# A change to a kernel

A Trainium2 kernel in Tile. Each change is traced through the code before it is run; then its result is given, and at the end why.

## The inputs

From the reference program:

~~~python
D_MODEL = 4096
BATCH = 1
SEQ = 256
DEPTH = 1
MIX_WIDTH = D_MODEL
ML_HEADS = 8
ML_DV = MIX_WIDTH // 2 // ML_HEADS
ML_DQK = ML_DV // 2
ML_WIDTH = ML_HEADS * ML_DV
ML_QK_WIDTH = ML_HEADS * ML_DQK
ML_CHUNK = 64
ML_CONV = 4
NSA_HEADS = 16
NSA_HD = (MIX_WIDTH - ML_WIDTH) // NSA_HEADS
NSA_GROUPS = 4
NSA_HPG = NSA_HEADS // NSA_GROUPS
NSA_WIDTH = NSA_HEADS * NSA_HD
NSA_KV_WIDTH = NSA_GROUPS * NSA_HD
CMP_STRIDE = 16
CMP_LEN = 2 * CMP_STRIDE
CMP_HIDDEN = 2 * NSA_HD
SEL_LEN = 64
SEL_TOPK = 16
SEL_QBLOCK = 64
WIN = 512
WIN_QBLOCK = 128
N_BRANCH = 3
REL_BUCKETS = 32
REL_MAX_DIST = 128
PLE_DIM = 256
EPS = 1e-6
NEG_INF = -1e30
FORCE_SCORE = 1e4
IN_SPLITS = (ML_QK_WIDTH, ML_QK_WIDTH, ML_WIDTH, ML_WIDTH, ML_WIDTH, ML_HEADS, ML_HEADS,
             NSA_WIDTH, NSA_KV_WIDTH, NSA_KV_WIDTH, NSA_KV_WIDTH, NSA_KV_WIDTH,
             NSA_KV_WIDTH, NSA_KV_WIDTH, NSA_HEADS * N_BRANCH, NSA_WIDTH)
IN_WIDTH = sum(IN_SPLITS)
_drawn_inputs = setup_inputs
def setup_inputs(seed: int = 0) -> dict:
    key = jax.random.key(seed)
    ks = jax.random.split(key, 20)
    L = DEPTH
    def nrm(k, shape, s):
        return s * jax.random.normal(k, shape, jnp.float32)
    return {
        'x': nrm(ks[0], (BATCH, SEQ, D_MODEL), 1.0),
        'p': nrm(ks[1], (DEPTH, BATCH, SEQ, PLE_DIM), 1.0),
        'norm_w': 1.0 + nrm(ks[2], (L, D_MODEL), 0.05),
        'w_in': nrm(ks[3], (L, D_MODEL, IN_WIDTH), D_MODEL ** -0.5),
        'ml_conv_w': nrm(ks[4], (L, ML_CONV, 2 * ML_QK_WIDTH), ML_CONV ** -0.5),
        'ml_i_bias': nrm(ks[5], (L, ML_HEADS), 0.1),
        'ml_f_bias': 3.0 + nrm(ks[6], (L, ML_HEADS), 0.5),
        'ml_head_norm_w': 1.0 + nrm(ks[7], (L, ML_HEADS, ML_DV), 0.05),
        'nsa_q_norm_w': 1.0 + nrm(ks[8], (L, NSA_HD), 0.05),
        'nsa_k_norm_w': 1.0 + nrm(ks[9], (L, N_BRANCH, NSA_HD), 0.05),
        'cmp_pe_k': nrm(ks[10], (L, CMP_LEN, NSA_HD), 0.1),
        'cmp_pe_v': nrm(ks[11], (L, CMP_LEN, NSA_HD), 0.1),
        'cmp_k_w1': nrm(ks[12], (L, CMP_LEN * NSA_HD, CMP_HIDDEN), (CMP_LEN * NSA_HD) ** -0.5),
        'cmp_k_w2': nrm(ks[13], (L, CMP_HIDDEN, NSA_HD), CMP_HIDDEN ** -0.5),
        'cmp_v_w1': nrm(ks[14], (L, CMP_LEN * NSA_HD, CMP_HIDDEN), (CMP_LEN * NSA_HD) ** -0.5),
        'cmp_v_w2': nrm(ks[15], (L, CMP_HIDDEN, NSA_HD), CMP_HIDDEN ** -0.5),
        'rel_bias': nrm(ks[16], (REL_BUCKETS, NSA_HEADS), 0.5),
        'w_out': nrm(ks[17], (L, MIX_WIDTH, D_MODEL), MIX_WIDTH ** -0.5),
        'ple_proj': nrm(ks[18], (L, PLE_DIM, D_MODEL), PLE_DIM ** -0.5),
        'ple_gate': nrm(ks[19], (L, D_MODEL, D_MODEL), D_MODEL ** -0.5),
    }
def setup_inputs(seed=0):
    import zlib
    import numpy as np
    out = dict(_drawn_inputs(seed))
    spreads = {}
    factors = {'ml_i_bias': 64.0,
     'ml_head_norm_w': 5.669,
     'nsa_q_norm_w': 8.0,
     'nsa_k_norm_w': 8.0,
     'cmp_pe_k': 8.0,
     'cmp_pe_v': 5.381,
     'rel_bias': 6.063}
    for name, (base, spread) in spreads.items():
        noise = np.random.default_rng([zlib.crc32(name.encode()), seed]).standard_normal(out[name].shape)
        drawn = base * np.exp(spread * noise) if base else spread * noise
        out[name] = __import__('jax').numpy.asarray(drawn.astype(out[name].dtype))
    for name, factor in factors.items():
        out[name] = (out[name] * factor).astype(out[name].dtype)
    return out
~~~

## The kernel

This version passes the check below.

~~~python
from collections import deque
from contextlib import ExitStack
import numpy as np
import concourse.bass as bass
import concourse.tile as tile
from concourse import mybir
from concourse._compat import with_exitstack
from concourse.masks import make_identity
F32 = mybir.dt.float32
F32R = mybir.dt.float32r
AF = mybir.ActivationFunctionType
OP = mybir.AluOpType
AX = mybir.AxisListType
S = 256
D = 4096
EPS = 1e-6
NEG = -1e30
NCMP = 15
HD = 128
COLS = {"kc": 10256, "vc": 10768, "ks": 11280, "vs": 11792, "kw": 12304, "vw": 12816}
COLS.update({f"nz{i}": 13376 + 512 * i for i in range(4)})
COLS.update({f"nq{i}": 8208 + 512 * i for i in range(4)})
COLS.update({f"mq{i}": 512 * i for i in range(2)})
COLS.update({f"mk{i}": 1024 + 512 * i for i in range(2)})
COLS.update({f"mv{i}": 2048 + 512 * i for i in range(4)})
COLS.update({f"mo{i}": 4096 + 512 * i for i in range(4)})
COLS.update({f"mz{i}": 6144 + 512 * i for i in range(4)})
ORDER = ["kc", "vc", "small", "ks", "kw", "vs", "vw",
         "nz0", "nq0", "nz1", "mz0", "nq1", "nz2", "mz1", "nq2", "nz3", "mz2", "nq3", "mz3",
         "mq0", "mk0", "mv0", "mv1", "mq1", "mk1", "mv2", "mv3", "mo0", "mo1", "mo2", "mo3"]
WIDE = [n for n in ORDER if n != "small"]
LOOK = 2
XN = (14, 17, 20, 23)
RAWB = 5
@with_exitstack
def hymba_block(ctx: ExitStack, tc: tile.TileContext, a, out: bass.AP):
    nc = tc.nc
    MM = nc.tensor.matmul
    cp = ctx.enter_context(tc.tile_pool(name="consts", bufs=1))
    wk = ctx.enter_context(tc.tile_pool(name="work", bufs=1))
    psp = ctx.enter_context(tc.tile_pool(name="psum", bufs=1, space=bass.MemoryType.PSUM))
    drp = ctx.enter_context(tc.tile_pool(name="dram", bufs=1, space=bass.MemoryType.DRAM))
    ctx.enter_context(tc.manual_schedule())
    def side(i, shape):
        return psp.tile(shape, F32, tag=f"sd{i}", name=f"sd{i}")
    def utile(shape):
        return wk.tile(shape, F32, tag="u", name="u", bufs=3)
    def sqtile(shape):
        return wk.tile(shape, F32, tag="sq", name="sq")
    def stile(shape):
        return wk.tile(shape, F32, tag="s", name="s", bufs=3)
    def pttile(shape):
        return wk.tile(shape, F32, tag="pt", name="pt", bufs=2)
    def small(shape, tag, bufs=2):
        return wk.tile(shape, F32, tag=tag, name=tag, bufs=bufs)
    def const(name, shape):
        t = cp.tile(shape, F32, name=name + "_c")
        nc.gpsimd.dma_start(t, a[name])
        return t
    nw = cp.tile([128, 32], F32, name="nw")
    nc.scalar.dma_start(nw, a["nw"])
    warm = utile([128, 512])
    nc.vector.memset(warm, 0.0)
    nc.scalar.activation(warm[:, 0:1], warm[:, 1:2], AF.Copy)
    wps = side(3, [128, 512])
    for _ in range(3):
        MM(wps, warm[:, 128:256], warm, start=True, stop=True)
    idn = cp.tile([128, 128], F32, name="idn")
    make_identity(nc, idn)
    epst = cp.tile([128, 1], F32, name="epst")
    nc.gpsimd.memset(epst, EPS)
    ones = cp.tile([8, 128], F32, name="ones")
    nc.gpsimd.memset(ones, 1.0)
    rel33 = cp.tile([33, 16], F32, name="rel33")
    nc.gpsimd.memset(rel33, NEG)
    nc.gpsimd.dma_start(rel33[0:32, :], a["rel"])
    oh = sqtile([33, 864])
    nc.gpsimd.dma_start(oh, a["onehot"])
    qnw = const("qnw", [128, 1])
    knw = const("knw", [128, 3])
    pe = const("pe", [128, 2, 32])
    gb = const("gbias", [8, 2])
    mask01 = const("mask01", [128, 2, NCMP])
    future = const("future", [128, 128])
    fold = const("fold", [128, 64])
    cwt = const("convw", [128, 16, 4])
    hnw = const("hnw", [128, 16])
    w2 = const("w2", [128, 4, 128])
    rt = cp.tile([128, 2], F32, name="rt")
    cw = cp.tile([128, 3], F32, name="cw")
    biasc = cp.tile([128, 23, 16], F32, name="biasc")
    nc.gpsimd.memset(biasc[:, 15:23], NEG)
    gi = cp.tile([128, 2, 64], F32, name="gi")
    sg = cp.tile([128, 2, 48], F32, name="sg")
    kct = cp.tile([128, 4, NCMP], F32, name="kct")
    vcmp = cp.tile([128, 4, 128], F32, name="vcmp")
    mrow = cp.tile([8, 256], F32, name="mrow")
    gt = cp.tile([128, 3, 8], F32, name="gt")
    em = cp.tile([128, 2, 8], F32, name="em")
    hss = cp.tile([128, 2, 8], F32, name="hss")
    rr = cp.tile([128, 2, 8], F32, name="rr")
    rext_d = drp.tile([16, 128, 384], F32, name="rext_d")
    fifo, urgent = deque(), deque()
    done = set()
    def step():
        for queue in (urgent, fifo):
            while queue:
                try:
                    next(queue[0])
                    return True
                except StopIteration:
                    queue.popleft()
        return False
    def require(flag):
        n = 0
        while flag not in done:
            n += 1
            assert step() and n < 10000, flag
    def rsqrt(dst, src, n):
        nc.scalar.activation(dst, src, AF.Sqrt, scale=1.0 / n, bias=epst[0:dst.shape[0]])
        nc.vector.reciprocal(dst, dst)
    def scaled(dst, ps, t, eng):
        if eng:
            nc.scalar.activation(dst, ps, AF.Copy, scale=rt[:, t:t + 1])
        else:
            nc.vector.tensor_scalar(dst, ps, rt[:, t:t + 1], None, op0=OP.mult)
    nat = [None] * 4
    def t_rms():
        ssq = small([128, 2, 4], "ssq")
        for j in range(4):
            while f"xn{j}" not in done:
                yield
            for t in range(2):
                nc.scalar.activation(nat[j][:, t], nat[j][:, t], AF.Square, accum_out=ssq[:, t, j:j + 1])
                yield
        ss = small([128, 2], "ss")
        nc.vector.tensor_reduce(ss, ssq, axis=AX.X, op=OP.add)
        yield
        rsqrt(rt, ss, D)
        yield
    def t_tables():
        nc.vector.tensor_scalar(cw, knw, qnw[:, 0:1], HD ** -0.5, op0=OP.mult, op1=OP.mult)
        p0 = side(0, [16, 384])
        MM(p0, rel33, oh[:, 0:384], start=True, stop=True)
        p1 = side(1, [128, 15, 16])
        for c in range(15):
            i0 = 384 + 128 - 16 * c - 31 + 255
            MM(p1[:, c, :], oh[:, i0:i0 + 128], rel33, start=True, stop=True)
            if c % 5 == 4:
                yield
        rext = stile([16, 384])
        nc.vector.tensor_copy(rext, p0)
        nc.gpsimd.dma_start(rext_d, rext[:, None, :].to_broadcast([16, 128, 384]))
        nc.vector.tensor_copy(biasc[:, 0:15], p1)
        yield
    def evac_u(ps, flag):
        u = utile([128, 2, 512])
        scaled(u[:, 0], ps[0], 0, True)
        scaled(u[:, 1], ps[1], 1, False)
        done.add(flag)
        return u
    def transposed(u, t):
        p = side(t, [128, 4, 128])
        for i in range(4):
            nc.tensor.transpose(p[:, i, :], u[:, t, i * 128:(i + 1) * 128], idn)
        return p
    held = {}
    def t_c(ps, flag, kv):
        u = evac_u(ps, flag)
        yield
        ct = wk.tile([128, 4, 256], F32, tag="qt", name="ct", bufs=2)
        held[f"c{kv}"] = ct
        pp = [transposed(u, 0), transposed(u, 1)]
        yield
        nc.scalar.activation(ct[:, :, 0:128], pp[0], AF.Copy)
        nc.vector.tensor_copy(ct[:, :, 128:256], pp[1])
        yield
    xq = [None] * 4
    def t_xp():
        for q in range(4):
            raw = utile([128, 8, 120])
            for kv in range(2):
                o = 16 * (q // 2)
                v = held[f"c{kv}"][:, :, o:o + 240].rearrange("p g (b l) -> p g b l", l=16)
                l0 = 8 * (q % 2)
                for g in range(4):
                    nc.vector.tensor_tensor(
                        raw[:, :, kv * 60 + g * 15:kv * 60 + (g + 1) * 15].rearrange("p l b -> p b l"),
                        v[:, g, :, l0:l0 + 8],
                        pe[:, kv, None, 8 * q:8 * q + 8].to_broadcast([128, 15, 8]), op=OP.add)
                yield
            xq[q] = wk.tile([128, 2, 8, 120], F32R, tag=f"nat{q}", name=f"xq{q}")
            nc.scalar.activation(xq[q][:, 0], raw, AF.Copy)
            nc.vector.tensor_sub(xq[q][:, 1], raw, xq[q][:, 0])
            done.add(f"xq{q}")
            yield
    def t_small(ps, flag):
        st = stile([128, 256])
        nc.vector.tensor_copy(st, ps[0][:, 0:256])
        done.add(flag)
        yield
        p = side(0, [128, 2, 64])
        for t in range(2):
            MM(p[:, t, :], st[:, t * 128:(t + 1) * 128], fold, start=True, stop=True)
        yield
        for t in range(2):
            scaled(gi[:, t], p[:, t], t, t == 0)
        yield
        nc.scalar.activation(sg, gi[:, :, 16:64], AF.Sigmoid)
        yield
        p = side(0, [8, 2, 256])
        for t in range(2):
            for k in range(2):
                nc.tensor.transpose(p[:, k, t * 128:(t + 1) * 128], gi[:, t, 8 * k:8 * k + 8], idn)
        yield
        rows = sqtile([8, 4, 256])
        li, xf, na, ft = (rows[:, k] for k in range(4))
        nc.scalar.activation(li, p[:, 0], AF.Identity, bias=gb[:, 0:1])
        nc.scalar.activation(xf, p[:, 1], AF.Identity, bias=gb[:, 1:2])
        nc.vector.scalar_tensor_tensor(na, xf, -1.0, xf, op0=OP.mult, op1=OP.min)
        nc.vector.tensor_scalar_min(xf, xf, 0.0)
        yield
        nc.scalar.activation(na, na, AF.Exp)
        nc.scalar.activation(na, na, AF.Ln, bias=1.0)
        yield
        nc.vector.tensor_sub(xf, xf, na)
        for t in range(2):
            c = slice(t * 128, (t + 1) * 128)
            nc.vector.tensor_tensor_scan(ft[:, c], ones, xf[:, c], 0.0, OP.mult, OP.add)
        yield
        nc.vector.tensor_sub(li, li, ft)
        nc.vector.tensor_tensor_scan(mrow[:, 0:128], li[:, 0:128], li[:, 0:128], 0.0, OP.max, OP.max)
        c0 = small([8, 1], "c0", 1)
        nc.vector.tensor_add(c0, ft[:, 127:128], mrow[:, 127:128])
        nc.vector.tensor_tensor_scan(mrow[:, 128:256], li[:, 128:256], li[:, 128:256], c0, OP.max, OP.max)
        yield
        gx = na[:, 0:128]
        nc.vector.tensor_scalar(gx, li[:, 0:128], ft[:, 127:128], None, op0=OP.add)
        nc.vector.tensor_add(ft, ft, mrow)
        yield
        p = side(1, [128, 5, 8])
        for i, src in enumerate((li[:, 0:128], gx, li[:, 128:256], ft[:, 0:128], ft[:, 128:256])):
            nc.tensor.transpose(p[:, i, :], src, idn[0:8, 0:8])
        yield
        nc.vector.tensor_copy(gt, p[:, 0:3, :])
        nc.scalar.activation(em, p[:, 3:5, :], AF.Exp, scale=-1.0)
        yield
    def normed(u):
        sq = sqtile([128, 8, 128])
        v = u.rearrange("p t (h d) -> p (t h) d", d=128)
        nc.scalar.activation(sq, v, AF.Square)
        yield
        ss = small([128, 8], "ss8")
        nc.vector.tensor_reduce(ss, sq, axis=AX.X, op=OP.add)
        yield
        nc.scalar.activation(ss, ss, AF.Sqrt, scale=1.0 / HD, bias=epst)
        yield
        nc.vector.reciprocal(ss, ss)
        nc.vector.tensor_tensor(v, v, ss[:, :, None].to_broadcast([128, 8, 128]), op=OP.mult)
        yield
    def t_k(ps, flag, br):
        u = evac_u(ps, flag)
        yield
        if br == 0:
            held["kT"] = wk.tile([128, 4, 2, 256], F32, tag="a", name="kT")
        kt = held["kT"]
        yield from normed(u)
        pp = [transposed(u, 0), transposed(u, 1)]
        yield
        nc.scalar.activation(kt[:, :, br, 0:128], pp[0], AF.Copy, scale=cw[:, br + 1:br + 2])
        nc.vector.tensor_scalar(kt[:, :, br, 128:256], pp[1], cw[:, br + 1:br + 2], None, op0=OP.mult)
        yield
    def t_v(ps, flag, br):
        if br == 0:
            held["v"] = wk.tile([128, 2, 2, 512], F32, tag="b", name="vsw")
        for t in range(2):
            scaled(held["v"][:, t, br], ps[t], t, t == 0)
        done.add(flag)
        yield
    def t_cmp(ps):
        hs = pttile([120, 512])
        nc.scalar.activation(hs, ps, AF.Silu)
        hp = sqtile([128, 2, 4, 128])
        nc.gpsimd.memset(hp, 0.0)
        yield
        p = side(0, [128, 4, 120])
        for c in range(4):
            nc.tensor.transpose(p[:, c, :], hs[:, c * 128:(c + 1) * 128], idn[0:120, 0:120])
        yield
        hk = stile([128, 2, 60])
        nc.vector.tensor_copy(hk, p[:, 0:2, 0:60])
        for h in range(4):
            for c in range(2):
                nc.vector.tensor_copy(hp[:, c, :, 32 * h:32 * h + NCMP],
                                      p[:, 2 + c, 60:120].rearrange("p (g b) -> p g b", b=NCMP))
            if h % 2:
                yield
        pk = side(1, [60, 128])
        pv = side(2, [128, 4, 128])
        for c in range(2):
            MM(pk, hk[:, c, :], w2[:, c, :], start=(c == 0), stop=(c == 1))
        for g in range(4):
            for c in range(2):
                MM(pv[:, g, :], hp[:, c, g, :], w2[:, 2 + c, :], start=(c == 0), stop=(c == 1))
        yield
        ss = small([128, 1], "ss1")
        kn = stile([60, 128])
        nc.scalar.activation(kn, pk, AF.Square, accum_out=ss[0:60])
        nc.scalar.activation(vcmp, pv, AF.Copy)
        yield
        rsqrt(ss[0:60], ss[0:60], HD)
        kn = stile([60, 128])
        nc.scalar.activation(kn, pk, AF.Copy, scale=ss[0:60, 0:1])
        yield
        p = side(3, [128, 60])
        nc.tensor.transpose(p, kn, idn[0:60, 0:60])
        yield
        nc.vector.tensor_scalar(kct, p.rearrange("p (g b) -> p g b", b=NCMP), cw[:, 0:1], None, op0=OP.mult)
        yield
    def t_nz(ps, flag, i):
        j = 2 + i // 2
        if i % 2 == 0:
            nat[j] = wk.tile([128, 2, 1024], F32, tag=f"nat{j}", name=f"y{j}")
        c = (i % 2) * 512
        for t in range(2):
            nc.scalar.activation(nat[j][:, t, c:c + 512], ps[t], AF.Silu, scale=rt[:, t:t + 1])
        done.add(flag)
        yield
    def t_nq(ps, flag, g):
        u = evac_u(ps, flag)
        yield
        yield from normed(u)
        pp = [transposed(u, 0), transposed(u, 1)]
        yield
        qt = wk.tile([128, 4, 256], F32, tag="qt", name="qt", bufs=2)
        nc.scalar.activation(qt[:, :, 0:128], pp[0], AF.Copy)
        nc.vector.tensor_copy(qt[:, :, 128:256], pp[1])
        tb = {}
        def load_tb(h):
            tb[h] = wk.tile([128, 256], F32, tag="tb", name="tb", bufs=3)
            nc.gpsimd.dma_start(tb[h], bass.AP(tensor=rext_d.tensor,
                                               offset=rext_d.offset + (4 * g + h) * 128 * 384 + 127,
                                               ap=[[383, 128], [1, 256]]))
        for h in range(2):
            load_tb(h)
        yield
        pc = side(0, [128, 8, NCMP])
        for t in range(2):
            for h in range(4):
                MM(pc[:, 4 * t + h, :], qt[:, h, t * 128:(t + 1) * 128], kct[:, g, :], start=True, stop=True)
        yield
        sc = small([128, 8, 32], "sc", 1)
        nc.gpsimd.memset(sc, 0.0)
        scv = sc[:, :, 0:NCMP]
        for t in range(2):
            nc.vector.tensor_tensor(scv[:, 4 * t:4 * t + 4], pc[:, 4 * t:4 * t + 4],
                                    biasc[:, 8 - 8 * t:23 - 8 * t, 4 * g:4 * g + 4].rearrange("p c h -> p h c"), op=OP.add)
        m8 = small([128, 8], "mx8")
        nc.vector.tensor_reduce(m8, scv, axis=AX.X, op=OP.max)
        nc.vector.tensor_tensor(scv, scv, m8[:, :, None].to_broadcast([128, 8, NCMP]), op=OP.subtract)
        yield
        nc.scalar.activation(scv, scv, AF.Exp)
        yield
        sm = small([128, 8], "sm8")
        nc.vector.tensor_reduce(sm, scv, axis=AX.X, op=OP.add)
        nc.vector.reciprocal(sm, sm)
        sg4 = sg.rearrange("p t (h b) -> p t h b", b=3)
        nc.vector.tensor_tensor(sm.rearrange("p (t h) -> p t h", t=2), sm.rearrange("p (t h) -> p t h", t=2),
                                sg4[:, :, 4 * g:4 * g + 4, 0], op=OP.mult)
        nc.vector.tensor_tensor(scv, scv, sm[:, :, None].to_broadcast([128, 8, NCMP]), op=OP.mult)
        for t in range(2):
            nc.vector.tensor_tensor(scv[:, 4 * t:4 * t + 4], scv[:, 4 * t:4 * t + 4],
                                    mask01[:, t, None, :].to_broadcast([128, 4, NCMP]), op=OP.mult)
        yield
        pp = side(1, [128, 2, 128])
        for t in range(2):
            nc.tensor.transpose(pp[:, t, :], sc[:, 4 * t:4 * t + 4, :].rearrange("p h c -> p (h c)"), idn)
        yield
        pct = small([128, 2, 128], "pct", 1)
        nc.vector.tensor_copy(pct, pp)
        o = [side(2, [128, 4, 128]), side(3, [128, 4, 128])]
        kt, v = held["kT"], held["v"]
        units = [(h, t) for h in range(4) for t in range(2)]
        sb, mx, sums, ptb, psd = {}, {}, {}, {}, {}
        def scores(i):
            h, t = units[i]
            n = 128 * (t + 1)
            psd[i] = side(0, [128, 2, n])
            MM(psd[i], qt[:, h, t * 128:(t + 1) * 128], kt[:, g, :, 0:n], start=True, stop=True)
            if t == 0 and h + 2 < 4:
                load_tb(h + 2)
        def bias_max(i):
            h, t = units[i]
            n = 128 * (t + 1)
            sb[i] = stile([128, 2, n])
            bias = tb[h] if t else tb[h][:, 128:256]
            nc.vector.tensor_tensor(sb[i], psd[i], bias[:, None, :].to_broadcast([128, 2, n]), op=OP.add)
            mx[i] = small([128, 2], "mx2", 3)
            nc.vector.tensor_reduce(mx[i], sb[i], axis=AX.X, op=OP.max, negate=True)
        def expo(i):
            sums[i] = small([128, 2], "sm2", 3)
            for b in range(2):
                nc.scalar.activation(sb[i][:, b], sb[i][:, b], AF.Exp, bias=mx[i][:, b:b + 1],
                                     accum_out=sums[i][:, b:b + 1])
        def coef(i):
            h, t = units[i]
            nc.vector.reciprocal(sums[i], sums[i])
            nc.vector.tensor_mul(sums[i], sums[i], sg4[:, t, 4 * g + h, 1:3])
        def scale(i):
            for b in range(2):
                nc.scalar.activation(sb[i][:, b], sb[i][:, b], AF.Copy, scale=sums[i][:, b:b + 1])
        def trans(i):
            h, t = units[i]
            psd[i] = side(1, [128, 2, t + 1, 128])
            for b in range(2):
                for s in range(t + 1):
                    nc.tensor.transpose(psd[i][:, b, s, :], sb[i][:, b, s * 128:(s + 1) * 128], idn)
        def copy_pt(i):
            h, t = units[i]
            ptb[i] = pttile([128, 2, t + 1, 128])
            nc.vector.tensor_copy(ptb[i], psd[i])
        def pv(i):
            h, t = units[i]
            MM(o[t][:, h, :], pct[32 * h:32 * h + NCMP, t, :], vcmp[32 * h:32 * h + NCMP, g, :],
               start=True, stop=False)
            for b in range(2):
                for s in range(t + 1):
                    MM(o[t][:, h, :], ptb[i][:, b, s, :], v[:, s, b, g * 128:(g + 1) * 128],
                       start=False, stop=(b == 1 and s == t))
        def at(f, i):
            if 0 <= i < 8:
                f(i)
        for i in range(11):
            at(scores, i)
            at(scale, i - 2)
            at(expo, i - 1)
            at(copy_pt, i - 3)
            yield
            at(coef, i - 1)
            at(bias_max, i)
            at(trans, i - 2)
            at(pv, i - 3)
            yield
        y = nat[2 + g // 2]
        for t in range(2):
            yc = y[:, t, (g % 2) * 512:(g % 2) * 512 + 512]
            nc.vector.tensor_tensor(yc, o[t].rearrange("p h d -> p (h d)"), yc, op=OP.mult)
        yield
    def t_mqk(ps, flag, k, j):
        u = evac_u(ps, flag)
        yield
        pp = [transposed(u, 0), transposed(u, 1)]
        c = utile([128, 4, 259])
        nc.gpsimd.memset(c[:, :, 0:3], 0.0)
        yield
        nc.scalar.activation(c[:, :, 3:131], pp[0], AF.Copy)
        nc.vector.tensor_copy(c[:, :, 131:259], pp[1])
        yield
        acc = sqtile([128, 4, 256])
        for h in range(4):
            w = cwt[:, 8 * k + 4 * j + h]
            nc.vector.tensor_scalar(acc[:, h], c[:, h, 0:256], w[:, 0:1], None, op0=OP.mult)
            for i in range(1, 4):
                nc.vector.scalar_tensor_tensor(acc[:, h], c[:, h, i:i + 256], w[:, i:i + 1], acc[:, h],
                                               op0=OP.mult, op1=OP.add)
            yield
        r = wk.tile([128, 4, 256], F32, tag="qt", name="mqk", bufs=2)
        nc.scalar.activation(r, acc, AF.Silu)
        held[f"m{k}"] = r
        yield
    def t_mv(ps, flag, j):
        if j % 2 == 0:
            held["mv"] = wk.tile([128, 2, 4, 257], F32, tag="b", name="mv")
            nc.gpsimd.memset(held["mv"][:, :, :, 256:257], 1.0)
        for t in range(2):
            scaled(held["mv"][:, t, 2 * (j % 2):2 * (j % 2) + 2, 0:256],
                   ps[t].rearrange("p (h d) -> p h d", d=256), t, t == 0)
        done.add(flag)
        yield
    def t_mlstm(j):
        q, k, v = held["m0"], held["m1"], held["mv"]
        for hl in range(4):
            h = 4 * j + hl
            mb = side(0, [128, 2, 128])
            MM(mb.rearrange("p a b -> p (a b)"), idn[0:8, h:h + 1].to_broadcast([8, 128]), mrow, start=True, stop=True)
            ps = side(1, [128, 3, 128])
            MM(ps[:, 0:2, :].rearrange("p a b -> p (a b)"), k[:, hl, 0:128], q[:, hl, :], start=True, stop=True)
            MM(ps[:, 2, :], k[:, hl, 128:256], q[:, hl, 128:256], start=True, stop=True)
            yield
            w = stile([128, 3, 128])
            tm = stile([128, 2, 128])
            nc.vector.tensor_tensor(tm, mb, future[:, None, :].to_broadcast([128, 2, 128]), op=OP.add)
            nc.scalar.activation(w[:, 1], mb[:, 1], AF.Exp, bias=gt[:, 1, h:h + 1], scale=-1.0)
            yield
            nc.scalar.activation(w[:, 0], tm[:, 0], AF.Exp, bias=gt[:, 0, h:h + 1], scale=-1.0)
            nc.scalar.activation(w[:, 2], tm[:, 1], AF.Exp, bias=gt[:, 2, h:h + 1], scale=-1.0)
            yield
            sc = pttile([128, 3, 128])
            nc.vector.scalar_tensor_tensor(sc, ps, 128 ** -0.5, w, op0=OP.mult, op1=OP.mult)
            yield
            n = [side(2, [128, 257]), side(3, [128, 257])]
            MM(n[0], sc[:, 0], v[:, 0, hl, :], start=True, stop=True)
            MM(n[1], sc[:, 1], v[:, 0, hl, :], start=True, stop=False)
            MM(n[1], sc[:, 2], v[:, 1, hl, :], start=False, stop=True)
            yield
            y = nat[h // 4]
            dn = small([128, 2], "dn")
            for t in range(2):
                den = n[t][:, 256:257]
                d = dn[:, t:t + 1]
                nc.vector.tensor_tensor(d, den, em[:, t, h:h + 1], op=OP.max)
                nc.vector.scalar_tensor_tensor(d, den, -1.0, d, op0=OP.mult, op1=OP.max)
            nc.vector.reciprocal(dn, dn)
            for t in range(2):
                yc = y[:, t, (h % 4) * 256:(h % 4) * 256 + 256]
                nc.vector.scalar_tensor_tensor(yc, n[t][:, 0:256], dn[:, t:t + 1], yc, op0=OP.mult, op1=OP.mult)
            yield
            jk = stile([128, 2, 256])
            for t in range(2):
                nc.scalar.activation(jk[:, t], n[t][:, 0:256], AF.Square, scale=dn[:, t:t + 1],
                                     accum_out=hss[:, t, h:h + 1])
            yield
        hs = slice(4 * j, 4 * j + 4)
        rsqrt(rr[:, :, hs], hss[:, :, hs], 256)
        yield
    def t_mz(ps, flag, j):
        if j % 2 == 0:
            nat[j // 2] = wk.tile([128, 2, 1024], F32, tag=f"nat{j // 2}", name=f"y{j // 2}")
        c = (j % 2) * 512
        for t in range(2):
            nc.scalar.activation(nat[j // 2][:, t, c:c + 512], ps[t], AF.Silu, scale=rt[:, t:t + 1])
        done.add(flag)
        yield
    def t_mo(ps, flag, j):
        u = utile([128, 2, 512])
        for t in range(2):
            nc.scalar.activation(u[:, t], ps[t], AF.Sigmoid, scale=rt[:, t:t + 1])
        done.add(flag)
        yield
        for t in range(2):
            for h in (2 * j, 2 * j + 1):
                yc = nat[h // 4][:, t, (h % 4) * 256:(h % 4) * 256 + 256]
                nc.vector.scalar_tensor_tensor(yc, yc, rr[:, t, h:h + 1], u[:, t, (h % 2) * 256:(h % 2) * 256 + 256],
                                               op0=OP.mult, op1=OP.mult)
        yield
    sh, sl = [None] * 8, [None] * 8
    def new_stat(c):
        sh[c] = wk.tile([128, 4, 256], F32R, tag=f"sh{c}", name=f"sh{c}")
        sl[c] = wk.tile([128, 4, 256], F32R, tag=f"sl{c}", name=f"sl{c}")
    def t_stat(chunks, weighted):
        def trans(c, col0, gate, flag):
            src, o = nat[col0 // 1024], col0 % 1024
            pp = [side(2 * (c % 2) + half, [128, 2, 256]) for half in range(2)]
            for i in range(4):
                for t in range(2):
                    k = o + i * 128
                    nc.tensor.transpose(pp[i // 2][:, i % 2, t * 128:(t + 1) * 128], src[:, t, k:k + 128], idn)
            return pp
        def split(pp, c, col0, gate, flag):
            new_stat(c)
            for half in range(2):
                p = pp[half]
                if col0 // 128 in weighted:
                    for i in range(2):
                        k = 2 * half + i
                        wc = hnw[:, col0 // 128 + k:col0 // 128 + k + 1]
                        nc.scalar.activation(sh[c][:, k], p[:, i], AF.Copy, scale=wc)
                        nc.vector.scalar_tensor_tensor(sl[c][:, k], p[:, i], wc, sh[c][:, k],
                                                       op0=OP.mult, op1=OP.subtract)
                else:
                    hs = slice(2 * half, 2 * half + 2)
                    nc.scalar.activation(sh[c][:, hs], p, AF.Copy)
                    nc.vector.tensor_sub(sl[c][:, hs], p, sh[c][:, hs])
            done.add(flag)
        last = None
        for ch in chunks:
            while ch[2] not in done:
                yield
            pp = trans(*ch)
            if last:
                split(*last)
            last = (pp, *ch)
            yield
        split(*last)
        yield
    units = []
    def gemm_unit(src, mm, pre=None, post=None, narrow=False):
        units.append(dict(src=src, mm=mm, pre=pre, post=post, narrow=narrow))
    ngroup = [0]
    evq = []
    def wide_group(name, w, stat_flag, post, marks=None, after=None):
        flag = f"ev_{name}"
        box = {}
        prev = evq[-2] if len(evq) >= 2 else None
        evq.append(flag)
        def start():
            if prev:
                require(prev)
            box["ps"] = [psp.tile([128, 512], F32, tag=f"mm{t}", name=f"mm{t}", bufs=2) for t in range(2)]
        for u in range(16):
            def mm(hi, lo, u=u):
                for j in range(2):
                    c, k = divmod(2 * u + j, 4)
                    first, last = (u == 0 and j == 0), (u == 15 and j == 1)
                    for s, m, st in ((sh, hi, first), (sl, hi, False)):
                        for t in range(2):
                            MM(box["ps"][t], s[c][:, k, t * 128:(t + 1) * 128], m[:, j, :], start=st, stop=False)
                    for t in range(2):
                        MM(box["ps"][t], sh[c][:, k, t * 128:(t + 1) * 128], lo[:, j, :], start=False, stop=last)
            def pre(u=u):
                if u == 0:
                    start()
                if stat_flag and u % 2 == 0:
                    require(f"{stat_flag}{u // 2}")
            def fin(u=u):
                if marks and u % 2:
                    done.add(f"{marks}{u // 2}")
                if u == 15:
                    post(box["ps"], flag)
            gemm_unit(w[u], mm, pre, fin)
            if after:
                after(u)
    def add(*gens):
        fifo.extend(gens)
    xraw = {}
    def split_x(k):
        c, kk = divmod(k, 4)
        if kk == 0:
            new_stat(c)
        x = xraw[c][:, kk]
        nc.scalar.activation(sh[c][:, kk], x, AF.Copy, scale=nw[:, k:k + 1])
        nc.vector.scalar_tensor_tensor(sl[c][:, kk], x, nw[:, k:k + 1], sh[c][:, kk],
                                       op0=OP.mult, op1=OP.subtract)
    def p1_post(name):
        kind, i = name[:2], name[2:]
        i = int(i) if i.isdigit() else 0
        def post(ps, flag):
            if name == "kc":
                add(t_c(ps, flag, 0))
            elif name == "vc":
                add(t_c(ps, flag, 1), t_xp())
            elif name in ("ks", "kw"):
                add(t_k(ps, flag, int(name == "kw")))
            elif name in ("vs", "vw"):
                add(t_v(ps, flag, int(name == "vw")))
            elif kind == "nz":
                urgent.append(t_nz(ps, flag, i))
            elif kind == "nq":
                add(t_nq(ps, flag, i))
            elif kind in ("mq", "mk"):
                add(t_mqk(ps, flag, int(kind == "mk"), i))
            elif kind == "mv":
                add(t_mv(ps, flag, i))
                if i % 2:
                    add(t_mlstm(i // 2))
            elif kind == "mz":
                urgent.append(t_mz(ps, flag, i))
            elif kind == "mo":
                add(t_mo(ps, flag, i))
                ch = [(c, (c * 512 + 2048) % 4096, f"p1_{c}", f"y{c}") for c in range(8)]
                if i == 2:
                    add(t_stat(ch[:7], range(16)))
                if i == 3:
                    add(t_stat(ch[7:], range(16)))
        return post
    def small_group():
        flag = "ev_small"
        box = {}
        prev = evq[-2]
        evq.append(flag)
        def pre():
            require(prev)
            box["ps"] = [psp.tile([128, 512], F32, tag=f"mm{t}", name=f"mm{t}", bufs=2) for t in range(2)]
        for u in range(4):
            def mm(hi, lo, u=u):
                for j in range(8):
                    c, k = divmod(8 * u + j, 4)
                    MM(box["ps"][0][:, 0:256], hi[:, j], sh[c][:, k], start=(u == 0 and j == 0), stop=False,
                       skip_group_check=True)
                    MM(box["ps"][0][0:64, 0:256], hi[:, j, 0:64], sl[c][:, k], start=False, stop=(u == 3 and j == 7),
                       skip_group_check=True)
            gemm_unit(a["w_small"][u], mm, pre if u == 0 else None,
                      (lambda: add(t_small(box["ps"], flag))) if u == 3 else None, narrow=True)
    cbox = {}
    def cmp_unit(u):
        def pre():
            if u == 0:
                cbox["ps"] = side(3, [120, 512])
            if u % 4 == 0:
                require(f"xq{u // 4}")
        def mm(hi, lo):
            o = cbox["ps"]
            for j in range(2):
                l = 2 * u + j
                x = xq[l // 8]
                MM(o, x[:, 0, l % 8, :], hi[:, j, :], start=(l == 0), stop=False)
                MM(o, x[:, 1, l % 8, :], hi[:, j, :], start=False, stop=False)
                MM(o, x[:, 0, l % 8, :], lo[:, j, :], start=False, stop=(l == 31))
        gemm_unit(a["w1"][u], mm, pre, (lambda: add(t_cmp(cbox["ps"]))) if u == 15 else None)
    for name in ORDER:
        if name == "small":
            small_group()
        else:
            wide_group(name, a["w_in"][WIDE.index(name)], None, p1_post(name),
                       marks="p1_" if name == ORDER[-1] else None,
                       after=cmp_unit if name == "vw" else None)
    start2 = len(units)
    def load_x(n):
        held[f"x{n}"] = utile([128, 2, 512])
        nc.gpsimd.dma_start(held[f"x{n}"], a["x"][:, n * 512:(n + 1) * 512].rearrange("(t p) c -> p t c", p=128))
    def t_x1(ps, flag, n):
        if n % 2 == 0:
            nat[n // 2] = wk.tile([128, 2, 1024], F32, tag=f"nat{n // 2}", name=f"x1_{n // 2}")
        for t in range(2):
            nc.vector.tensor_add(nat[n // 2][:, t, (n % 2) * 512:(n % 2) * 512 + 512], ps[t], held[f"x{n}"][:, t])
        done.add(flag)
        if n + 2 < 8:
            load_x(n + 2)
        yield
    def p2_post(n):
        def post(ps, flag):
            add(t_x1(ps, flag, n))
            ch = [(c, c * 512, f"p2_{c}", f"r{c}") for c in range(8)]
            if n == 6:
                add(t_stat(ch[:7], ()))
            if n == 7:
                add(t_stat(ch[7:], ()))
        return post
    for n in range(8):
        wide_group(f"o{n}", a["w_out"][n], "y" if n == 0 else None, p2_post(n), marks="p2_" if n == 7 else None)
    pbox = {}
    def proj_unit(n):
        def mm(hi, lo):
            ps = [side(2 * (n % 2) + t, [128, 512]) for t in range(2)]
            ph, pl = held["ph"], held["pl"]
            for t in range(2):
                tk = slice(t * 128, (t + 1) * 128)
                for j in range(2):
                    MM(ps[t], ph[:, j, tk], hi[:, j, :], start=(j == 0), stop=False)
                    MM(ps[t], pl[:, j, tk], hi[:, j, :], start=False, stop=False)
                    MM(ps[t], ph[:, j, tk], lo[:, j, :], start=False, stop=(j == 1))
            pbox[n] = ps
        gemm_unit(a["ple_proj"][n], mm, (lambda: require("r7")) if n == 0 else None)
    def t_p():
        pr = pttile([128, 2, 256])
        nc.gpsimd.dma_start(pr, a["p"])
        yield
        ph = wk.tile([128, 2, 256], F32R, tag="a", name="ph")
        pl = wk.tile([128, 2, 256], F32R, tag="b", name="pl")
        nc.scalar.activation(ph, pr, AF.Copy)
        nc.vector.tensor_sub(pl, pr, ph)
        held["ph"], held["pl"] = ph, pl
        yield
    def t_out(ps, flag, n):
        u = utile([128, 2, 512])
        for t in range(2):
            nc.scalar.activation(u[:, t], ps[t], AF.Sigmoid)
        done.add(flag)
        if n < 7:
            yield
        for t in range(2):
            nc.vector.tensor_tensor(u[:, t], u[:, t], pbox[n][t], op=OP.mult)
            nc.vector.tensor_add(u[:, t], u[:, t], nat[n // 2][:, t, (n % 2) * 512:(n % 2) * 512 + 512])
            (nc.gpsimd if n < 7 else nc.sync).dma_start(out[t * 128:(t + 1) * 128, n * 512:(n + 1) * 512], u[:, t])
            if n < 7:
                yield
    for n in range(8):
        wide_group(f"g{n}", a["ple_gate"][n], "r" if n == 0 else None,
                   lambda ps, flag, n=n: add(t_out(ps, flag, n)), after=lambda u, n=n: proj_unit(n) if u == 7 else None)
    raws, splits = {}, {}
    def load(n):
        if n < 16:
            c, k = n // 2, 2 * (n % 2)
            if k == 0:
                xraw[c] = utile([128, 4, 256])
            nc.sync.dma_start(xraw[c][:, k:k + 2], a["xt"][c, :, k:k + 2])
        raws[n] = wk.tile([128, 8, 64] if units[n]["narrow"] else [128, 2, 512], F32, tag="raw", name="raw", bufs=RAWB)
        if n == 0:
            for j in range(2):
                nc.sync.dma_start(raws[n][:, j], units[n]["src"][:, j])
        else:
            nc.sync.dma_start(raws[n], units[n]["src"])
        if n in XN:
            j = XN.index(n)
            nat[j] = wk.tile([128, 2, 1024], F32, tag=f"nat{j}", name=f"xn{j}")
            nc.sync.dma_start(nat[j], a["x"][:, j * 1024:(j + 1) * 1024].rearrange("(t p) c -> p t c", p=128))
    def split(n):
        r = raws.pop(n)
        if n == 0:
            hi = wk.tile([128, 2, 512], F32R, tag="whi", name="whi", bufs=LOOK + 1)
            lo = wk.tile([128, 2, 512], F32R, tag="wlo", name="wlo", bufs=LOOK + 1)
            for j in range(2):
                split_x(j)
                nc.scalar.activation(hi[:, j], r[:, j], AF.Copy)
                nc.vector.tensor_sub(lo[:, j], r[:, j], hi[:, j])
            splits[n] = (hi, lo)
            return
        if n < 16:
            split_x(2 * n)
            split_x(2 * n + 1)
        if n - 1 in XN:
            done.add(f"xn{XN.index(n - 1)}")
        if units[n]["narrow"]:
            hl = wk.tile([128, 8, 128], F32R, tag="whi", name="whl", bufs=LOOK + 1)
            nc.scalar.activation(hl[:, :, 0:64], r, AF.Copy)
            nc.vector.tensor_sub(hl[:, :, 64:128], r, hl[:, :, 0:64])
            splits[n] = (hl, None)
            return
        hi = wk.tile([128, 2, 512], F32R, tag="whi", name="whi", bufs=LOOK + 1)
        lo = wk.tile([128, 2, 512], F32R, tag="wlo", name="wlo", bufs=LOOK + 1)
        nc.scalar.activation(hi, r, AF.Copy)
        nc.vector.tensor_sub(lo, r, hi)
        splits[n] = (hi, lo)
    N = len(units)
    nload = 0
    while nload < RAWB:
        load(nload)
        nload += 1
    add(t_tables(), t_rms())
    for n in range(LOOK):
        split(n)
        load(nload)
        nload += 1
    for n in range(N):
        if n + LOOK < N:
            split(n + LOOK)
        if nload < N:
            load(nload)
            nload += 1
        if n == start2 + 4:
            add(t_p())
            load_x(0)
            load_x(1)
        un = units[n]
        if un["pre"]:
            un["pre"]()
        un["mm"](*splits.pop(n))
        if un["post"]:
            un["post"]()
        if n >= 3:
            step()
    while step():
        pass
def _bucket(dist):
    n = np.maximum(dist, 0)
    nf = np.maximum(n, 1).astype(np.float32)
    large = 16 + (np.log(nf / np.float32(16)) / np.float32(np.log(8.0)) * np.float32(16)).astype(np.int32)
    return np.where(n < 16, n, np.minimum(large, 31))
def _onehot():
    d = np.concatenate([255 - np.arange(384), np.arange(480) - 255])
    o = np.zeros((33, d.size), np.float32)
    o[np.where(d < 0, 32, _bucket(d)), np.arange(d.size)] = 1.0
    return o
def _blocks(w, cols, roll=0):
    k = w.shape[0]
    o = np.empty((len(cols), k // 256, 128, 2, 512), w.dtype)
    for g, c in enumerate(cols):
        b = w[:, c:c + 512]
        if roll:
            b = np.concatenate([b[roll:], b[:roll]])
        o[g] = b.reshape(k // 256, 2, 128, 512).transpose(0, 2, 1, 3)
    return o
def _layout(i):
    x = i["x"][0]
    w_in = i["w_in"][0]
    wide = [512 * n for n in range(8)]
    c = np.ascontiguousarray
    t = np.arange(256)[:, None]
    valid = (t >= 16 * np.arange(NCMP)[None] + 31).astype(np.float32)
    ar = {
        "x": c(x),
        "xt": c(x.T.reshape(8, 4, 128, 256).transpose(0, 2, 1, 3)),
        "w_in": _blocks(w_in, [COLS[n] for n in WIDE]),
        "w_out": _blocks(i["w_out"][0], wide, 2048),
        "ple_gate": _blocks(i["ple_gate"][0], wide),
        "ple_proj": _blocks(i["ple_proj"][0], wide)[:, 0],
        "p": c(i["p"][0, 0].T.reshape(2, 128, 256).transpose(1, 0, 2)),
        "w_small": c(np.concatenate([w_in[:, 8192:8208], w_in[:, 13328:13376]], 1)
                     .reshape(4, 8, 128, 64).transpose(0, 2, 1, 3)),
        "w1": c(np.concatenate([i["cmp_k_w1"][0], i["cmp_v_w1"][0]], 1)
                .reshape(16, 2, 128, 512).transpose(0, 2, 1, 3)),
        "w2": c(np.concatenate([i["cmp_k_w2"][0], i["cmp_v_w2"][0]], 0).reshape(4, 128, 128).transpose(1, 0, 2)),
        "nw": c(i["norm_w"][0].reshape(32, 128).T),
        "rel": c(i["rel_bias"]),
        "onehot": _onehot(),
        "qnw": c(i["nsa_q_norm_w"][0].reshape(128, 1)),
        "knw": c(i["nsa_k_norm_w"][0].T),
        "pe": c(np.stack([i["cmp_pe_k"][0].T, i["cmp_pe_v"][0].T], 1)),
        "gbias": c(np.stack([i["ml_i_bias"][0], i["ml_f_bias"][0]], 1)),
        "mask01": c(valid.reshape(2, 128, NCMP).transpose(1, 0, 2)),
        "future": np.where(np.arange(128)[:, None] > np.arange(128)[None], np.float32(-NEG), np.float32(0)),
        "fold": np.concatenate([np.eye(64, dtype=np.float32)] * 2),
        "convw": c(i["ml_conv_w"][0].reshape(4, 16, 128).transpose(2, 1, 0)),
        "hnw": c(i["ml_head_norm_w"][0].reshape(16, 128).T),
    }
    return ar
def kernel(**inputs):
    import concourse.bacc as _bacc
    from concourse.bass_utils import run_bass_kernel_spmd as _run
    arrays = _layout({n: np.asarray(v) for n, v in inputs.items()})
    nc = _bacc.Bacc("TRN2", target_bir_lowering=False, num_devices=1)
    args = {n: nc.dram_tensor(f"in_{n}", v.shape, mybir.dt.from_np(v.dtype), kind="ExternalInput").ap()
            for n, v in arrays.items()}
    out = nc.dram_tensor("out_x", (S, D), F32, kind="ExternalOutput").ap()
    with tile.TileContext(nc) as tc:
        hymba_block(tc, args, out)
    r = _run(nc, [{f"in_{n}": v for n, v in arrays.items()}], core_ids=[0])
    return r.results[0]["out_x"].reshape(1, S, D)
~~~

## The check

Each version is built for the chip and then run in the instruction-level simulator with its race detector on. The run must end, and the outputs must be finite and agree with the reference within bounds. A version can fail by a data race, a semaphore race, a deadlock, NaN or inf, wrong values, a read of memory that it has not written, or a refusal by the build. The simulator fills memory that was never written with NaN and refuses most reads of bytes that still belong to an earlier tile. Tile gives a tile its slot at its first write; tiles of one tag take their slots in the order in which the code first writes them, while other ready work may be reordered; a deadlock over slots is found when the kernel is built. The race detector takes semaphore waits and drains, with what follows from them, as order. Queue order serves between TensorE's matmuls and transposes, except in the row-tile case below; on another engine it does not order a compute instruction's write after an earlier compute instruction's read, whatever the distance. It also counts as data races, when nothing orders them, two engines on one PSUM bank and 32-partition quadrant, reads included; two matmuls from different row tiles of one tiling mode into one bank and quadrant; and two Pool instructions in which different Q7 cores both read or both write the same 16 partitions, the cores being counted from each operand's start partition. A wait on an engine's compute instruction covers its earlier compute instructions. Most reads of SBUF or PSUM bytes last written under another tensor's name are refused, padding included.

## Change 1, to the kernel above

~~~diff
--- before.py
+++ after.py
@@ -30,7 +30,7 @@
          "mq0", "mk0", "mv0", "mv1", "mq1", "mk1", "mv2", "mv3", "mo0", "mo1", "mo2", "mo3"]
 WIDE = [n for n in ORDER if n != "small"]
 LOOK = 2
-XN = (14, 17, 20, 23)
+XN = (16, 19, 22, 25)
 RAWB = 5
 @with_exitstack
 def hymba_block(ctx: ExitStack, tc: tile.TileContext, a, out: bass.AP):
@@ -74,8 +74,6 @@
     rel33 = cp.tile([33, 16], F32, name="rel33")
     nc.gpsimd.memset(rel33, NEG)
     nc.gpsimd.dma_start(rel33[0:32, :], a["rel"])
-    oh = sqtile([33, 864])
-    nc.gpsimd.dma_start(oh, a["onehot"])
     qnw = const("qnw", [128, 1])
     knw = const("knw", [128, 3])
     pe = const("pe", [128, 2, 32])
@@ -137,9 +135,13 @@
         nc.vector.tensor_reduce(ss, ssq, axis=AX.X, op=OP.add)
         yield
         rsqrt(rt, ss, D)
+        nc.vector.tensor_scalar(cw, knw, qnw[:, 0:1], HD ** -0.5, op0=OP.mult, op1=OP.mult)
         yield
     def t_tables():
-        nc.vector.tensor_scalar(cw, knw, qnw[:, 0:1], HD ** -0.5, op0=OP.mult, op1=OP.mult)
+        oh = sqtile([33, 864])
+        nc.gpsimd.dma_start(oh, a["onehot"])
+        for _ in range(4):
+            yield
         p0 = side(0, [16, 384])
         MM(p0, rel33, oh[:, 0:384], start=True, stop=True)
         p1 = side(1, [128, 15, 16])
@@ -598,7 +600,15 @@
                 require(prev)
             box["ps"] = [psp.tile([128, 512], F32, tag=f"mm{t}", name=f"mm{t}", bufs=2) for t in range(2)]
         for u in range(16):
+            def mm_end(hi, lo):
+                for t in range(2):
+                    for j in range(2):
+                        for n, (s, m) in enumerate(((sh, hi), (sl, hi), (sh, lo))):
+                            MM(box["ps"][t], s[7][:, 2 + j, t * 128:(t + 1) * 128], m[:, j, :], start=False,
+                               stop=(j == 1 and n == 2))
             def mm(hi, lo, u=u):
+                if u == 15 and name == "g7":
+                    return mm_end(hi, lo)
                 for j in range(2):
                     c, k = divmod(2 * u + j, 4)
                     first, last = (u == 0 and j == 0), (u == 15 and j == 1)
@@ -641,6 +651,8 @@
                 add(t_c(ps, flag, 1), t_xp())
             elif name in ("ks", "kw"):
                 add(t_k(ps, flag, int(name == "kw")))
+                if name == "kw":
+                    add(t_tables())
             elif name in ("vs", "vw"):
                 add(t_v(ps, flag, int(name == "vw")))
             elif kind == "nz":
@@ -675,10 +687,8 @@
             def mm(hi, lo, u=u):
                 for j in range(8):
                     c, k = divmod(8 * u + j, 4)
-                    MM(box["ps"][0][:, 0:256], hi[:, j], sh[c][:, k], start=(u == 0 and j == 0), stop=False,
-                       skip_group_check=True)
-                    MM(box["ps"][0][0:64, 0:256], hi[:, j, 0:64], sl[c][:, k], start=False, stop=(u == 3 and j == 7),
-                       skip_group_check=True)
+                    MM(box["ps"][0][:, 0:256], hi[:, j], sh[c][:, k], start=(u == 0 and j == 0), stop=False)
+                    MM(box["ps"][0][:, 0:256], hi[:, j], sl[c][:, k], start=False, stop=(u == 3 and j == 7))
             gemm_unit(a["w_small"][u], mm, pre if u == 0 else None,
                       (lambda: add(t_small(box["ps"], flag))) if u == 3 else None, narrow=True)
     cbox = {}
@@ -753,17 +763,24 @@
         yield
     def t_out(ps, flag, n):
         u = utile([128, 2, 512])
+        if n == 7:
+            for t in range(2):
+                for c in (slice(0, 256), slice(256, 512)):
+                    nc.scalar.activation(u[:, t, c], ps[t][:, c], AF.Sigmoid)
+                    nc.vector.tensor_tensor(u[:, t, c], u[:, t, c], pbox[n][t][:, c], op=OP.mult)
+                    nc.vector.tensor_add(u[:, t, c], u[:, t, c], nat[3][:, t, 512 + c.start:512 + c.stop])
+                nc.sync.dma_start(out[t * 128:(t + 1) * 128, n * 512:(n + 1) * 512], u[:, t])
+            done.add(flag)
+            return
         for t in range(2):
             nc.scalar.activation(u[:, t], ps[t], AF.Sigmoid)
         done.add(flag)
-        if n < 7:
-            yield
+        yield
         for t in range(2):
             nc.vector.tensor_tensor(u[:, t], u[:, t], pbox[n][t], op=OP.mult)
             nc.vector.tensor_add(u[:, t], u[:, t], nat[n // 2][:, t, (n % 2) * 512:(n % 2) * 512 + 512])
-            (nc.gpsimd if n < 7 else nc.sync).dma_start(out[t * 128:(t + 1) * 128, n * 512:(n + 1) * 512], u[:, t])
-            if n < 7:
-                yield
+            nc.gpsimd.dma_start(out[t * 128:(t + 1) * 128, n * 512:(n + 1) * 512], u[:, t])
+            yield
     for n in range(8):
         wide_group(f"g{n}", a["ple_gate"][n], "r" if n == 0 else None,
                    lambda ps, flag, n=n: add(t_out(ps, flag, n)), after=lambda u, n=n: proj_unit(n) if u == 7 else None)
@@ -816,7 +833,7 @@
     while nload < RAWB:
         load(nload)
         nload += 1
-    add(t_tables(), t_rms())
+    add(t_rms())
     for n in range(LOOK):
         split(n)
         load(nload)
~~~

### Trace

1. The hunks in order.
- `XN` becomes (16, 19, 22, 25): unit indices for the x loads into tags `nat0..3`, and the flags `xn0..3`.
- The early `oh = sqtile(...)` and its DMA are removed from the prologue (tag `sq`, one slot).
- `cw` moves from `t_tables` to the end of `t_rms`.
- `t_tables` now allocates and loads `oh`, yields four times, then uses banks `sd0` and `sd1` as before.
- `mm_end` replaces unit 15 of `g7`: banks `mm0`, `mm1`, operands `sh[7]`, `sl[7]`.
- `add(t_tables())` follows `t_k` for `kw`; it leaves the start-up `add`.
- `small_group`'s second matmul widens from 64 to 128 stationary columns and drops `skip_group_check`.
- `t_out` gets its own n == 7 branch in 256-column pieces, with no yields.

2. `XN`. Seven loads (0..6) precede the main loop, and iteration n then does `load(n+7)`, so `load(16)` falls at n=9 and `load(25)` at n=18. The flag comes from `if n - 1 in XN` in `split`: `split(17)` at n=15, `split(20)` at n=18, `split(23)` at n=21, `split(26)` at n=24. Each load is written before its flag. None of these units is narrow, and n=0's early return is not involved.

3. Does `rt` come too late for its first reader? `t_rms` is alone at the head of `fifo`. It does xn3's Squares at n=24 and 25, the reduce at 26, `rsqrt` and `cw` at 27. `t_c` for `kc` was queued at n=15 behind it and starts at n=28, when `evac_u` reads `rt`. The first `require` is `small_group`'s, at unit 32, for `ev_kc`: already set. `vc` at unit 16 has `prev` None and takes the second slot of `mm0`/`mm1`. No wait is unmet.

4. Slots of `nat0..3`: the x tiles are read by `t_rms`, and the `xq` tiles of those tags are first written in `t_xp`, behind `t_rms` in the same queue. The `y` tiles of `nz0` come after all units of `vw`, hence after the last `cmp_unit` matmul on `xq`. Order of first writes equals order of last uses. Tag `u`: `xraw` ends with `split(15)` at n=13, before the `evac_u` at n=28. Closed.

5. `cw`. Written by `nc.vector.tensor_scalar(cw, knw, qnw[:, 0:1], ...)` from two constants loaded by DMA. Its readers are `t_k` (`cw[:, br + 1:br + 2]`) and `t_cmp` (`cw[:, 0:1]`), all later in `fifo`. Nothing in `t_tables` reads it. Closed.

6. `oh` in tag `sq`. The order of first writes is now `rows` (`t_small`), `sq` of `ks`, `sq` of `kw`, `oh`, `hp` (`t_cmp`), then `nq0`'s. Only the head of `fifo` advances, and the `urgent` generators `t_nz` and `t_mz` take no `sq`. So `sq` of `kw` is fully read (Square, then reduce) before `oh`'s DMA is issued, and `oh`'s matmuls precede `hp`'s memset; the slot releases give the waits. The DMA fills all of [33, 864], and 864 floats fit the tag's 1024. Matmuls read `oh[:, 0:384]` and, for c=0, i0=384+128-31+255=736, ending at 864; for c=14, i0=512. In bounds.

7. Banks `sd0`, `sd1` in `t_tables`: the earlier occupants are `kw`'s transposes, evacuated in the last step of `t_k`. The following ones are `t_cmp`'s `side(0)` and `side(1)`, after `p0` and `p1` were copied. `cmp_unit` holds `sd3` through `vw`, and nothing in `t_k`, `t_tables` or `t_v` takes `sd3`. The warm-up's `wps` on `sd3` is long past. All `oh` matmuls have K=33 starting at partition 0, so one bank sees no second row tile. Closed.

8. Are `biasc` and `rext_d` ready for `nq0`? `t_tables` is queued before `t_v`, `t_cmp` and `t_nq`, so its writes are traced first. `biasc[:, 0:15]` is written by VectorE and `biasc[:, 15:23]` by the early memset, and VectorE reads them. `rext_d` is written by a DMA from GpSimd and read by `load_tb`, also from GpSimd. The Trainium skill (DMA: Bandwidth & Descriptors) warns that one queue does not order a read after an earlier DMA's write; a completion wait is needed. The gap shrinks here, so incidental order is weaker: `hp`'s memset waits on the `oh` readers, not on this DMA, and `tb`'s first tiles have no predecessor. The wait must come from Tile's read-after-write tracking. The read's access pattern carries `tensor=rext_d.tensor`, the same pool tensor as the write, so the access history names it. Its largest element is 127+127*383+255=49023, within the head's 49152. The order therefore rests on dataflow and not on distance. A small doubt stays with the hand-built pattern.

9. Tag `s` after the move: `st` in `t_small`, then `rext`, then `hk`, `kn`, `kn`. With three slots the second `kn` takes `rext`'s slot and waits for the DMA that reads `rext`. That DMA depends only on the copy of `p0`. No cycle.

10. `mm_end`. For u=15, 2u+j = 30, 31, so divmod by 4 gives c=7, k=2, 3: `s[7][:, 2 + j, ...]` agrees. Each bank gets six products: `sh*hi`, `sl*hi`, `sh*lo` for j=0, 1, all with `start=False`, and `stop` on j=1, n=2, the last for that t. The original has the same six. The names `box` and `name` are `wide_group`'s own; `n` is local. `start=True` was given at u=0. Closed.

11. `small_group`. `hl` is [128, 8, 128]: high half in columns 0:64, low half in 64:128, both written in `split`. The second matmul now adds `lo*sl` on output partitions 64..127, where the old code added nothing there. `fold` adds the two halves, so the result is (hi+lo)*(sh+sl): one more small correct term. Output is [128, 256], operands [128, 128] and [128, 256], start on the first and stop on the last of the same region. All 128 rows are one group, so dropping the skip leaves nothing irregular. Closed.

12. `t_out` at n == 7. The function still contains `yield`, so it is a generator; the first `next` runs the branch, and `return` raises StopIteration, which `step` catches with `popleft`. All its instructions are emitted by then. `step` may then return False, and only an empty queue remains. `pbox[7]` exists since the unit after u=7 of `g7`; nobody requires `ev_g7`.

13. Operands there: ScalarE reads `ps[t][:, c]`; VectorE multiplies SBUF `u` with PSUM `pbox[7][t][:, c]`, one PSUM input only. The banks are `mm0`/`mm1` against `sd2`/`sd3`, so the two engines do not share a bank. `nat[3][:, t, 512 + c.start:512 + c.stop]` equals the old (n % 2)*512 offset: 512:768, 768:1024. The PE finishing `ps[1]` while ScalarE reads `ps[0]` is on another bank. Each output DMA reads `u[:, t]` after both halves' adds, while later writes go to the other t. For n < 7 the removed conditions were always true. Closed.

14. No new tile or larger tag appears, so space is unchanged. Every suspicion closes. The riskiest new access is `load_tb`'s read of `rext_d`, now much nearer its write, closed by `tensor=rext_d.tensor` being tracked against the write `nc.gpsimd.dma_start(rext_d, ...)`. If that did not hold, a data race would be the first failure. The forecast is that the version passes.

Verdict before the run: it passes the check (chance of passing: 87 in 100).

### Result

The version passed the check.

## Why change 1 passed

A near version read memory that it had not written, or went out of bounds:

~~~text
RuntimeError: Attempt to read data for sbuf tensor cw_110 (id: 23) accessed memory that's uninitialized
~~~

From that version to this one:

~~~diff
--- before.py
+++ after.py
@@ -136,4 +136,5 @@
         yield
         rsqrt(rt, ss, D)
+        nc.vector.tensor_scalar(cw, knw, qnw[:, 0:1], HD ** -0.5, op0=OP.mult, op1=OP.mult)
         yield
     def t_tables():
@@ -142,5 +143,4 @@
         for _ in range(4):
             yield
-        nc.vector.tensor_scalar(cw, knw, qnw[:, 0:1], HD ** -0.5, op0=OP.mult, op1=OP.mult)
         p0 = side(0, [16, 384])
         MM(p0, rel33, oh[:, 0:384], start=True, stop=True)
~~~

`cw` could most easily have broken. Change 1 takes `t_tables()` out of the start-up `add` and queues it only in `p1_post`, by `add(t_tables())` after `add(t_k(ps, flag, int(name == "kw")))`. Both `t_k` generators therefore precede it in `fifo`, and each reads `cw[:, br + 1:br + 2]` as a scale. The line that keeps this right is the `nc.vector.tensor_scalar(cw, knw, qnw[:, 0:1], ...)` after `rsqrt(rt, ss, D)` in `t_rms`, now the only generator in the start-up `add`. `fifo` advances only its head, so `cw` is written before the first `t_k` issues.

The near version wrote `cw` after the four yields of `t_tables`, behind both `t_k`. Its message names `cw_110` as uninitialized. The reading instruction is not named; likely it is the ScalarE or VectorE evacuation in `t_k` for `ks`. The two versions differ only in where that write stands. The deciding rule, that a read traced before its only write finds unwritten memory, comes from the code's queue order and the message. In the kernel before the change, `add(t_tables(), t_rms())` wrote `cw` first of all.

The trace in hindsight. The forecast was right. Step 5 decided it: `cw` is written in `t_rms`, and its readers, in `t_k` and `t_cmp`, come later in `fifo`. Step 3's recount holds: `rsqrt` and `cw` at n=27, `t_c` at n=28. The last step ranked the `load_tb` read of `rext_d` as riskiest, while the near version's failure shows that `cw` was the tight place; step 5 had closed it in few words without saying that leaving the write in `t_tables` would fail. Step 8 rested partly on a guess that Tile tracks the hand-built `bass.AP` against the write; the pass settles that for the simulator's race detector only, not for the chip.

To carry over. When a generator is moved later in a work queue, list every tile it writes, and check that each one's first reader is still queued behind the write; a write needed earlier has to stand ahead of that reader, for example in a generator that runs first, as `cw` did.
